# A change to a kernel

A Trainium2 kernel in raw Bass. Each change is traced through the code before it is run; then its result is given, and at the end why.

## The inputs

From the reference program:

~~~python
D_MODEL = 1024
BATCH = 1
SEQ = 1024
DEPTH = 1
D_MIX = D_MODEL
NSA_HEADS = 8
NSA_KV_HEADS = 2
NSA_HEAD_DIM = 64
NSA_WIDTH = NSA_HEADS * NSA_HEAD_DIM
NSA_KV_WIDTH = NSA_KV_HEADS * NSA_HEAD_DIM
CMP_LEN = 32
CMP_STRIDE = 16
CMP_HIDDEN = 2 * NSA_HEAD_DIM
SLC_BLOCK = 64
SLC_TOPN = 16
WINDOW = 512
Q_BLOCK = 128
HG_HEADS = 4
HG_KEY_DIM = 128
HG_VAL_DIM = 128
HG_WIDTH = HG_HEADS * HG_VAL_DIM
HG_CHUNK = 64
ROPE_THETA = 500000.0
ROT_DIM = NSA_HEAD_DIM // 4
D_FF = 4 * D_MODEL
EPS = 1e-6
NEG = -1e30
IN_SPLITS = (NSA_WIDTH, NSA_KV_WIDTH, NSA_KV_WIDTH, NSA_KV_WIDTH, NSA_KV_WIDTH,
             NSA_KV_WIDTH, NSA_KV_WIDTH, NSA_HEADS * 3,
             HG_HEADS * HG_KEY_DIM, HG_HEADS * HG_KEY_DIM, HG_WIDTH, HG_WIDTH)
D_IN = sum(IN_SPLITS)
kernel_name = 'hymba_nsa_hgrn2_block'
_drawn_inputs = setup_inputs
def setup_inputs(seed: int = 0) -> dict:
    key = jax.random.key(seed)
    ks = jax.random.split(key, 18)
    f32 = jnp.float32
    def w(k, shape, fan_in):
        return jax.random.normal(k, shape, f32) * fan_in ** -0.5
    def gain(k, shape):
        return 1.0 + 0.02 * jax.random.normal(k, shape, f32)
    L = DEPTH
    return {
        'x': jax.random.normal(ks[0], (BATCH, SEQ, D_MODEL), f32),
        'attn_norm': gain(ks[1], (L, D_MODEL)),
        'w_in': w(ks[2], (L, D_MODEL, D_IN), D_MODEL),
        'q_norm': gain(ks[3], (L, NSA_HEAD_DIM)),
        'k_norm': gain(ks[4], (L, NSA_HEAD_DIM)),
        'cmp_pe_k': 0.02 * jax.random.normal(ks[5], (L, CMP_LEN, NSA_HEAD_DIM), f32),
        'cmp_w1_k': w(ks[6], (L, CMP_LEN * NSA_HEAD_DIM, CMP_HIDDEN), CMP_LEN * NSA_HEAD_DIM),
        'cmp_w2_k': w(ks[7], (L, CMP_HIDDEN, NSA_HEAD_DIM), CMP_HIDDEN),
        'cmp_pe_v': 0.02 * jax.random.normal(ks[8], (L, CMP_LEN, NSA_HEAD_DIM), f32),
        'cmp_w1_v': w(ks[9], (L, CMP_LEN * NSA_HEAD_DIM, CMP_HIDDEN), CMP_LEN * NSA_HEAD_DIM),
        'cmp_w2_v': w(ks[10], (L, CMP_HIDDEN, NSA_HEAD_DIM), CMP_HIDDEN),
        'nsa_out_norm': gain(ks[11], (L, NSA_WIDTH)),
        'hgrn_lb': 0.5 * jax.random.normal(ks[12], (L + 1, HG_HEADS * HG_KEY_DIM), f32),
        'hgrn_out_norm': gain(ks[13], (L, HG_VAL_DIM)),
        'w_out': w(ks[14], (L, D_MIX, D_MODEL), D_MIX),
        'mlp_norm': gain(ks[15], (L, D_MODEL)),
        'w_mlp_in': w(ks[16], (L, D_MODEL, D_FF), D_MODEL),
        'w_mlp_out': w(ks[17], (L, D_FF, D_MODEL), D_FF),
    }
def setup_inputs(seed=0):
    import zlib
    import numpy as np
    out = dict(_drawn_inputs(seed))
    spreads = {}
    factors = {'attn_norm': 3.052,
     'q_norm': 7.249,
     'k_norm': 8.0,
     'cmp_pe_k': 47.903,
     'nsa_out_norm': 36.96,
     'hgrn_out_norm': 7.829,
     'mlp_norm': 11.148,
     'cmp_pe_v': 8.0}
    for name, (base, spread) in spreads.items():
        noise = np.random.default_rng([zlib.crc32(name.encode()), seed]).standard_normal(out[name].shape)
        drawn = base * np.exp(spread * noise) if base else spread * noise
        out[name] = __import__('jax').numpy.asarray(drawn.astype(out[name].dtype))
    for name, factor in factors.items():
        out[name] = (out[name] * factor).astype(out[name].dtype)
    return out
~~~

## The kernel

This version passes the check below. Parts that the changes do not touch are left out, as marked.

~~~python
import numpy as np
import concourse.bass as bass
from concourse import mybir
F32 = mybir.dt.float32
F32R = mybir.dt.float32r
BF16 = mybir.dt.bfloat16
I32 = mybir.dt.int32
ALU = mybir.AluOpType
ACT = mybir.ActivationFunctionType
AX = mybir.AxisListType.X
P = 128
S = 1024
D = 1024
NT = S // P
KC = D // P
NH, NG, DK = 8, 2, 64
HPG = NH // NG
CMP_LEN, CMP_STRIDE = 32, 16
NCMP = (S - CMP_LEN) // CMP_STRIDE + 1
NCP = NCMP + 1
WIN_T = 512 // P
HH = 4
FF = 4096
BW = 512
EPS = 1e-6
NEG = -1e30
Q0, KC0, VC0, KS0, VS0, KW0, VW0, GT0 = 0, 512, 640, 768, 896, 1024, 1152, 1280
NSAW = 1304
HQ0, HI0 = NSAW, NSAW + 1024
NHEADCOL = KW0 // DK + NG
TAIL = NSAW - 2 * BW
LEVELS = [64, 32, 16, 8, 4, 2, 1]
NF = FF // BW
def as_bf16(a):
    return np.ascontiguousarray((a.view(np.uint32) >> 16).astype(np.uint16))
# ... lines 36 to 41 left out
    eye = np.eye(P, dtype=np.float32)
# ... lines 43 to 59 left out
    def __init__(self, sem):
        self.sem, self.base, self.n = sem, 0, 0
    def mark(self, ins):
        self.n += 1
        return ins.then_inc(self.sem, 1)
    def now(self):
        return self.base + self.n
    def wait(self, eng):
        eng.wait_ge(self.sem, self.now())
    def enter(self, trip, per):
        self.start, self.per = self.base + self.n, per
        self.base, self.n = trip * per + self.start, 0
    def leave(self, trips):
        assert self.n == self.per, (self.n, self.per)
        self.base, self.n = self.start + trips * self.per, 0
# ... lines 75 to 115 left out
    def place(self):
        last = [-1] * S_BANKS
        self.banks, self.before = [], []
        for j, (kind, _, _, tiles) in enumerate(self.items):
            choices = [[b] for b in range(S_BANKS)] if len(tiles) <= 4 else [[b, b + 1] for b in range(S_BANKS - 1)]
            mine = min(choices, key=lambda c: (any(self.output_near(last[b], j) for b in c), max(last[b] for b in c)))
            self.banks.append(mine)
            self.before.append([last[b] for b in mine if last[b] >= 0])
            for b in mine:
                last[b] = j
    def output_near(self, u, j):
        near = u >= 0 and self.items[u][0] == "cmp" and j < u + AHEAD + 3
        return near
    def pair(self, j):
        hh, k = divmod(j, self.per_head)
        return NT * hh + (k - 1) // 2
    def pair_end(self, n):
        return (NT + 1) * (n // NT) + 2 + n % NT
    def _prep(self, hh):
        self.prep[hh] = [len(self.groups), len(self.groups) + 1]
        for half in range(2):
            self.groups.append(dict(item=None, hh=hh, half=half, n=4))
PREP_AT = 9
PT_SLOTS = 10
P_SLOTS = 4
AHEAD = 3
S_BANKS = 4
T_BANK = 4
O_BANK = 6
D_SLOTS, E_SLOTS, X_SLOTS = 4, 3, 4
A_BANKS = (0, 1, 5, 6)
def program(nc, x, attn_norm, w_in, q_norm, k_norm, cmp_pe_k, cmp_w1_k, cmp_w2_k, cmp_pe_v, cmp_w1_v,
# ... lines 148 to 151 left out
    def sb(name, shape, dt, offset=None):
        if offset is None:
            n = 2 if dt == BF16 else 4
            for k in shape[1:]:
                n *= k
            n = (n + 31) // 32 * 32
            offset = at["small"]
            at["small"] += n
        return nc.alloc_sbuf_tensor_at(name, list(shape), dt, offset=base + offset)
    HT_H = sb("hT_high", [P, KC, S], F32R, 0)
    HT_L = sb("hT_low", [P, KC, S], F32R, 32768)
    RING = 4
# ... lines 164 to 166 left out
    NSA_AT, FM_AT, HV_AT = 90112, 131840, 164608
# ... lines 168 to 172 left out
    gain_row = sb("attn_gain", [P, D], F32, FM_AT + 8192)
    junk = sb("squares", [P, 2, D], F32, FM_AT + 12288)
    sq = sb("head_squares", [P, 2, NHEADCOL * DK], F32, HV_AT)
    rtmp = sb("rope_products", [P, 4, 14 * 8], F32, HV_AT + 9216)
    hsum, hrs_a, hrs_t, hrstd = (sb(n, [P, NT, 20], F32, HV_AT + 11264 + 640 * i)
                                 for i, n in enumerate(("h_sums", "h_rsqrt_a", "h_rsqrt_t", "h_rstd")))
    w1 = sb("cmp_w1", [P, 2, CMP_LEN, P], F32, HV_AT)
    kcab = sb("cmp_tokens", [P, 2, S], F32)
    KS_H = sb("k_high", [P, 2, NG, S], F32R, 0)
    KS_L = sb("k_low", [P, 2, NG, S], F32R, 16384)
    QT = sb("q_stack", [P, 2, S], F32R, 32768)
    probs = sb("probs", [P, P_SLOTS, S], F32, 65536)
    pT = sb("probs_T", [P, PT_SLOTS, BW], F32, 40960)
    masks = sb("masks", [P, 3 * P], BF16, 61440)
    cmask = sb("cmask", [P, NT * NCP], BF16, 62464)
    cdiff = sb("cmp_diff", [P, BW], F32, 81920)
    stage = sb("stage", [P, 2, NT, 2, DK], F32, 197376)
    hk = sb("hgrn_k", [P, NT, BW], F32, 0)
    hlf = sb("hgrn_logf", [P, 2, 2 * BW], F32, 16384)
    hE = sb("hgrn_exp", [P, E_SLOTS, BW], F32, 16384)
    hK0 = sb("hgrn_k0", [P, BW], F32, 22528)
    hX = sb("hgrn_kq", [P, X_SLOTS, BW], F32, 24576)
    hD = sb("hgrn_diff", [P, D_SLOTS, BW], F32, 32768)
# ... lines 196 to 213 left out
    eye = sb("eye", [P, P], F32)
    qg = sb("q_gain", [P, DK], F32)
    kg = sb("k_gain", [P, DK], F32)
    gates = sb("gates", [P, NT, 24], F32)
    valid = sb("valid", [P, NT], F32)
    ssq, rs_a, rs_t, rstd = (sb(n, [P, 64], F32) for n in ("sums_of_squares", "rsqrt_a", "rsqrt_t", "rstd"))
    eps = sb("eps", [P, 1], F32)
    pe_sb = sb("pe_rows", [CMP_LEN, 2, 2, DK], F32, 197376)
    peT = sb("peT", [P, 2, CMP_LEN], F32)
    lb_rows = sb("lb_rows", [2 * HH, P], F32, 197376 + 1024)
    negmax = sb("negmax", [P, 34], F32, 63488)
    rsums = sb("row_sums", [P, 2, NT, 2], F32, 63648)
    coef = sb("coef", [P, 2, NT, 2], F32, 63776)
    cmx = sb("cmp_max", [P, 3, NT], F32, 63904)
    lb = sb("lb", [P, 6, HH], F32)
    w2 = sb("cmp_w2", [P, 2, 2, DK], F32)
    kc_H = sb("cmp_k_high", [P, NG, NCP], F32R)
    kc_L = sb("cmp_k_low", [P, NG, NCP], F32R)
    vc = sb("cmp_v", [P, 2, NG, DK], F32)
    assert base + at["small"] <= nc.sbuf_usable_end, (base, at["small"], nc.sbuf_usable_end)
    ps = nc.alloc_psum_tensor("ps", [P, 8, BW], F32)
    ps_bf = None
    def sem(name):
        return nc.alloc_semaphore(name)
# ... lines 238 to 258 left out
    prep_done = sem("prep_done")
    c2_loaded = sem("cmp_w1_loaded")
    m_loaded = sem("masks_loaded")
    smallT = sem("pe_and_lb_transposed")
    smallT_out = sem("pe_and_lb_out")
    tokT_done = sem("cmp_tokens_transposed")
    tok_pe = sem("cmp_tokens_pe")
    hid_full = sem("cmp_hidden_full")
    hid_sig = sem("cmp_hidden_sigmoid")
    hid_step = sem("cmp_hidden_step")
    hid_ready = sem("cmp_hidden_ready")
    cmp_full = sem("cmp_full")
    cmp_high = sem("cmp_high")
# ... lines 272 to 317 left out
    sqd = sem("hidden_squared")
    h_high = sem("hidden_high_ready")
    h_low = sem("hidden_low_ready")
    m2_full = sem("mlp_out_full")
    out_sent = sem("out_sent")
    waits_passed = [sem("pool_waits_passed"), sem("dve_waits_passed")]
    NCONST = 14
    def stand_alone(eng):
        eng.sem_inc(waits_passed[eng is nc.vector])
    chunk_no = {"sp": 0, "pool": 0, "pe": 0}
    def load_chunk(eng, n, j, src, width=BW, first=False):
        if not first:
            eng.wait_ge(w_split, n + j - RING + 1)
        eng.dma_start(w_raw[:, j % RING, 0:width], src).then_inc(w_loaded[j % RING], 16)
    def split_chunk(eng, n, n4, j, width=BW, first=False):
        s = j % RING
        eng.wait_ge(w_loaded[s], (n4 + j // RING + 1) * 16)
        if not first:
            eng.wait_ge(w_used, n + j - RING + 1)
        stand_alone(eng)
        eng.tensor_copy(w_high[:, s, 0:width], w_raw[:, s, 0:width]).then_inc(w_highs, 1)
        eng.wait_ge(w_highs, n + j + 1)
        eng.tensor_tensor(w_low[:, s, 0:width], w_raw[:, s, 0:width],
                          w_high[:, s, 0:width].bitcast(F32), ALU.subtract).then_inc(w_split, 1)
    def three_passes(out_ap, a_hl, b_hl, first, last):
        ins = None
        for n, (i, j) in enumerate(((0, 0), (0, 1), (1, 0))):
            ins = nc.tensor.matmul(out_ap, a_hl[i], b_hl[j], start=first and n == 0, stop=last and n == 2)
        return ins
    def chunk_signals(ins, b, k, full):
        if b == 7:
            ins.then_inc(w_used, 1)
        elif k == KC - 1:
            ins.then_inc(full, 1)
    def rows_chunk(pe, n, j, width, full, bank_free=None):
        s, k = j % RING, j % KC
        pe.wait_ge(w_split, n + j + 1)
        for t in range(NT):
            if k == 0 and bank_free is not None:
                bank_free(t)
            a = [h[:, k, t * P:(t + 1) * P] for h in (HT_H, HT_L)]
            b = [w[:, s, 0:width] for w in (w_high, w_low)]
            chunk_signals(three_passes(ps[:, t, 0:width], a, b, k == 0, k == KC - 1), t, k, full)
    def cols_chunk(pe, n, j, full, bank_free=None):
        s, k = j % RING, j % KC
        pe.wait_ge(w_split, n + j + 1)
        for b in range(8):
            c, half = divmod(b, 2)
            if k == 0 and bank_free is not None:
                bank_free(b)
            a = [w[:, s, c * P:(c + 1) * P] for w in (w_high, w_low)]
            r = [h[:, k, half * BW:(half + 1) * BW] for h in (HT_H, HT_L)]
            chunk_signals(three_passes(ps[:, b, :], a, r, k == 0, k == KC - 1), b, k, full)
    def transpose_rows(pe, r, t, src):
        pe.wait_ge(rows_ready, NT * r + t + 1)
        for j in range(2):
            n = 2 * t + j
            if n >= 4:
                pe.wait_ge(rows_low, 16 * r + n - 3)
            for q in range(4):
                c = 4 * j + q
                ins = nc.tensor.transpose(ps[:, n % 4, q * P:(q + 1) * P], src[:, t % 2, c * P:(c + 1) * P], eye[:])
            ins.then_inc(rowsT_done, 1)
    def hT_slice(h, j, t):
        return h[:, 4 * j:4 * j + 4, t * P:(t + 1) * P]
    def bank4(b):
        return ps[:, b, :].rearrange("p (q c) -> p q c", q=4)
    def high_half(act, r, n, j, t):
        act.wait_ge(rowsT_done, 16 * r + n + 1)
        nc.scalar.activation(hT_slice(HT_H, j, t), bank4(n % 4), ACT.Copy).then_inc(rows_high, 1)
    def low_half(dve, r, n, j, t):
        dve.wait_ge(rows_high, 16 * r + n + 1)
        nc.vector.tensor_tensor(hT_slice(HT_L, j, t), bank4(n % 4), hT_slice(HT_H, j, t).bitcast(F32),
                                ALU.subtract).then_inc(rows_low, 1)
    def high_rows(act, r, t):
        for j in range(2):
            high_half(act, r, 2 * t + j, j, t)
    def low_rows(dve, r, t):
        for j in range(2):
            low_half(dve, r, 2 * t + j, j, t)
# ... lines 398 to 401 left out
    def cols_of(a, b):
        return [x[:, a:b] for x in norm_bufs]
    def root_act(act, bufs, width):
        sums, _, log, root = bufs
        n = roots["act"] = roots["act"] + 1
        act.activation(log, sums, ACT.Ln, bias=eps[:, 0:1], scale=1.0 / width).then_inc(logs_ready, 1)
        act.wait_ge(logs_ready, n)
        act.activation(root, log, ACT.Exp, scale=-0.5).then_inc(root_ready, 1)
# ... lines 410 to 418 left out
        vnorm.mark(dve.tensor_scalar(t, t, -0.5, 1.5, ALU.mult, ALU.add))
        vnorm.wait(dve)
        vnorm.mark(dve.tensor_tensor(r, r, t, ALU.mult))
        vnorm.wait(dve)
    hid2 = nsa[:, 0, KC0:KC0 + 2 * P]
    hid_e = nsa[:, 1, KC0:KC0 + P].rearrange("p (g n) -> p g n", g=NG)[:, :, 0:NCMP]
    hid_ps = ps[:, 5:7, 0:NCMP]
    it = Items()
    def key_stack(tensor, m):
        return tensor[:, m // 4, (m // 2) % 2, (m % 2) * BW:(m % 2 + 1) * BW]
    def stack_half(pe, m, slot, half):
        for q in range(4):
            ins = nc.tensor.transpose(ps[:, T_BANK + m % 2, q * P:(q + 1) * P],
                                      stage[:, slot, 4 * half + q, :, :].rearrange("p a d -> p (a d)"), eye[:])
        ins.then_inc(t_full, 1)
    def scores_view(j):
        w = len(it.items[j][3]) * P
        b = it.banks[j]
        return ps[:, b[0], 0:w] if w <= BW else ps[:, b[0]:b[0] + 2, 0:w // 2]
    def pt_free(eng, m, ib):
        n = it.groups[m]["ptn"] - PT_SLOTS
        if n >= 0:
            old = [u for u in it.groups if u.get("ptn") == n][0]
            eng.wait_ge(pv_done, ib + (old["item"] + 1))
    def tree_halves(ap, b):
        v = ap.rearrange("p (n c) -> p n c", c=2 * b)
        return v[:, :, 0:b], v[:, :, b:2 * b]
    def per_head(ap):
        return ap.rearrange("p (h t) -> p h t", h=HH)
# ... lines 448 to 452 left out
    W_OUT_AT = 8 * len(blocks)
    MLP_AT = W_OUT_AT + 16
    with nc.Block() as block:
        @block.sync
        def _(sp):
            for t in range(NT):
                sp.dma_start(x_in[:, t, :], x[0, t * P:(t + 1) * P, :]).then_inc(x_loaded[t], 16)
            for j in range(KC):
                load_chunk(sp, 0, j, w_in0[j * P:(j + 1) * P, 2 * BW:NSAW], TAIL, first=j < RING)
            for pair, col0 in enumerate((0, HQ0, HI0)):
                if pair == 2:
                    sp.wait_ge(prep_done, 1)
                    for kv, w in enumerate((cmp_w1_k, cmp_w1_v)):
                        for a in range(2):
                            sp.dma_start(w1[a * DK:(a + 1) * DK, kv, :, :], w[0].rearrange("(j d) h -> d j h", d=DK))\
                                .then_inc(c2_loaded, 16)
                with sp.Fori(0, 2) as i:
                    n = (i + (1 + 2 * pair)) * KC
                    for j in range(KC):
                        load_chunk(sp, n, j, w_in0[j * P:(j + 1) * P, bass.ds(i * BW + col0, BW)])
            sp.wait_ge(w_used, 8 * len(blocks))
            sp.dma_start(masks[:], c_masks.bitcast(BF16)).then_inc(m_loaded, 16)
            sp.dma_start(cmask[:], c_cmask.bitcast(BF16)).then_inc(m_loaded, 16)
            sp.wait_ge(o_free, 72)
            sp.dma_start(tree[:, :, :].rearrange("p n t -> p (n t)"), c_tree).then_inc(t_loaded, 16)
            sp.dma_start(ngain, nsa_out_norm[0].partition_broadcast(P)).then_inc(g_loaded, 16)
            sp.dma_start(hgain, hgrn_out_norm[0].partition_broadcast(P)).then_inc(g_loaded, 16)
            for blk in range(2):
                for k in range(KC):
                    if blk == 0 and k == RING:
                        sp.wait_ge(st_ready, NT + 1)
                        for t in range(NT):
                            sp.dma_start(x1[:, t, :], x[0, t * P:(t + 1) * P, :]).then_inc(x2_loaded, 16)
                    load_chunk(sp, W_OUT_AT, blk * KC + k, w_out[0, k * P:(k + 1) * P, blk * BW:(blk + 1) * BW])
            sp.wait_ge(rows_ready, 2 * NT)
            sp.dma_start(gain2[:], mlp_norm[0].partition_broadcast(P)).then_inc(g2_loaded, 16)
            with sp.Fori(0, NF) as i:
                for j in range(KC):
# ... lines 491 to 495 left out
            for t in range(NT):
                sp.wait_ge(res_out, 16 * (NF + 1) - NT + t + 1)
                sp.dma_start(out[0, t * P:(t + 1) * P, :], x1[:, t, :]).then_inc(out_sent, 16)
            sp.wait_ge(out_sent, 16 * NT)
        @block.gpsimd
        def _(pool):
# ... lines 502 to 510 left out
            def stage_head(n, slot, src):
                pool.tensor_copy(stage[:, slot, :, :, :], src.unsqueeze(2).to_broadcast([P, NT, 2, DK])).then_inc(stage_ready, 1)
            pool.wait_ge(hid_full, 2)
            for n in range(4):
                if n >= 2:
# ... lines 516 to 532 left out
            for n in range(4):
                f2 = fm[:, 1, 2 * n:2 * n + 2, :, :].rearrange("p c h t -> p (c h t)")
                pool.tensor_scalar(hk[:, 2 * n:2 * n + 2, :].rearrange("p c x -> p (c x)"), f2, -1.0, 1.0,
                                   ALU.mult, ALU.add).then_inc(k_done, 1)
            pool.wait_ge(bc_done, 4)
            with pool.Fori(0, NT) as c:
# ... lines 539 to 559 left out
        @block.scalar
        def _(act):
            for dst, src in ((rope[:, :, :], c_rope.rearrange("(t p) c -> p t c", p=P)), (eye[:], c_eye),
                             (valid[:], c_valid),
                             (gain_row[:], attn_norm[0].partition_broadcast(P)),
                             (qg[:], q_norm[0].partition_broadcast(P)), (kg[:], k_norm[0].partition_broadcast(P)),
                             (pe_sb[:, 0, 0, :], cmp_pe_k[0]), (pe_sb[:, 0, 1, :], cmp_pe_k[0]),
                             (pe_sb[:, 1, 0, :], cmp_pe_v[0]), (pe_sb[:, 1, 1, :], cmp_pe_v[0]),
                             (w2[:, 0, 0, :], cmp_w2_k[0]), (w2[:, 0, 1, :], cmp_w2_k[0]),
                             (w2[:, 1, 0, :], cmp_w2_v[0]), (lb_rows[:], hgrn_lb.rearrange("l (h d) -> (l h) d", d=P))):
                act.dma_start(dst, src).then_inc(c_loaded, 16)
            act.wait_ge(pool_set, 1)
            for g in range(2):
                for t in range(4 * g, 4 * g + 4):
# ... lines 574 to 581 left out
            for t in range(4, NT):
                high_rows(act, 0, t)
            def evacuate(b, blk, dst, func=ACT.Copy):
                if b < 7:
                    act.wait_ge(proj_full, blk * 7 + b + 1)
                else:
                    act.wait_ge(w_used, (blk + 1) * KC)
                act.activation(dst, ps[:, b, 0:dst.shape[-1]] if len(dst.shape) == 2 else
                               ps[:, b, :].rearrange("p (c t) -> p c t", t=P), func).then_inc(proj_out, 1)
# ... lines 591 to 595 left out
            for t in range(NT):
# ... lines 597 to 600 left out
                act.activation(sq[:, t % 2, :], nsa[:, t, 0:NHEADCOL * DK], ACT.Square).then_inc(sq_ready, 1)
            act.activation(gates[:, :, :], nsa[:, :, GT0:NSAW], ACT.Sigmoid).then_inc(gates_done, 1)
            act.wait_ge(sq_summed, NT)
            root_act(act, head_bufs, DK)
            for i, func in enumerate((ACT.Silu, ACT.Sigmoid)):
                for b in range(8):
                    c, half = divmod(b, 2)
                    evacuate(b, i + 3, fm[:, i, 4 * half:4 * half + 4, c, :], func)
            act.wait_ge(smallT, 1)
            act.activation(peT[:, :, :].rearrange("p a j -> p (a j)"), ps[:, 0, 0:2 * CMP_LEN], ACT.Copy).then_inc(smallT_out, 1)
            act.activation(lb[:, 0:2, :].rearrange("p a h -> p (a h)"), ps[:, 0, 64:64 + 2 * HH], ACT.Copy).then_inc(smallT_out, 1)
            act.wait_ge(hid_step, 3)
            act.activation(lb[:, 2:4, :], lb[:, 2:4, :], ACT.Exp).then_inc(lb_exp, 1)
            for kv in range(2):
                act.wait_ge(hid_full, kv + 1)
                act.activation(hid_e, hid_ps, ACT.Sigmoid).then_inc(hid_sig, 1)
                act.wait_ge(cmp_full, kv + 1)
                if kv == 0:
                    act.activation(kc_H[:, :, :].rearrange("p g n -> p (g n)"), ps[:, 0, 0:P], ACT.Copy).then_inc(cmp_high, 1)
            act.wait_ge(pool_set, 2)
            for a in range(2):
                act.activation(vc[a * DK:(a + 1) * DK, a, :, :].rearrange("p g d -> p (g d)"),
                               ps[a * DK:(a + 1) * DK, 7, 0:P], ACT.Copy).then_inc(cmp_high, 1)
            for i, func in enumerate((ACT.Copy, ACT.Silu)):
                for t in range(NT):
                    evacuate(t, i + 5, hv[:, i, t, :], func)
            for m in range(8):
                act.wait_ge(t_full, m + 1)
                act.activation(key_stack(KS_H, m), ps[:, T_BANK + m % 2, :], ACT.Copy).then_inc(t_act, 1)
            def att_act(g, pr):
                i = g * 2 + pr
                tb, ab, ib = i * len(it.groups) + 8, i * it.n_act + 8, i * len(it.items)
                def prep(hh):
                    for half, m in enumerate(it.prep[hh]):
                        act.wait_ge(t_full, tb + (m + 1))
                        act.activation(QT[:, hh, half * BW:(half + 1) * BW], ps[:, T_BANK + m % 2, :], ACT.Copy).then_inc(t_act, 1)
                def exponentials(j):
                    kind, hh, t, tiles = it.items[j]
                    act.wait_ge(max_done, ib + (j + 1))
                    act.wait_ge(t_full, tb + (it.of[j - P_SLOTS][-1] + 1 if j >= P_SLOTS else 0))
                    if kind == "cmp":
                        act.activation(probs[:, j % P_SLOTS, 0:BW], cdiff[:], ACT.Exp).then_inc(exp_done, 1)
# ... lines 643 to 655 left out
                for j in range(len(it.items)):
                    if j == PREP_AT:
                        prep(1)
                    for m in it.of[j]:
                        if it.groups[m]["act"]:
                            act.wait_ge(t_full, tb + (m + 1))
                            pt_free(act, m, ib)
                            n = it.groups[m]["n"] * P
                            act.activation(pT[:, it.groups[m]["pt"], 0:n], ps[:, T_BANK + m % 2, 0:n], ACT.Copy).then_inc(t_act, 1)
                    if j + 2 < len(it.items):
                        exponentials(j + 2)
# ... lines 667 to 681 left out
            with act.Fori(0, NT) as c:
# ... lines 683 to 690 left out
                act.wait_ge(st_ready, c + 1)
                act.activation(hK0[:], hk[:, bass.ds(c, 1), :].rearrange("p a x -> p (a x)"), ACT.Copy).then_inc(k0_ready, 1)
                act.wait_ge(de_ready, c + 1)
                act.activation(hEe[:, 1, :], hDe[:], ACT.Exp).then_inc(ee_ready, 1)
# ... lines 695 to 725 left out
                def high(b):
                    act.wait_ge(sqd, i * 8 + (b + 1))
                    c, half = divmod(b, 2)
                    act.activation(h1_H[:, c, half * BW:(half + 1) * BW], relu2[:, b % 4, :], ACT.Copy).then_inc(h_high, 1)
# ... lines 730 to 739 left out
        def _(dve):
            dve.wait_ge(c_loaded, 16 * NCONST)
            def rows(t):
                if t >= 2:
                    dve.wait_ge(rowsT_done, 2 * (t - 1))
                dve.scalar_tensor_tensor(row[:, t % 2, :], x_in[:, t, :], rstd[:, t:t + 1], gain_row[:],
                                         ALU.mult, ALU.mult).then_inc(rows_ready, 1)
# ... lines 747 to 753 left out
            for t in range(NT):
                dve.wait_ge(sq_ready, t + 1)
                dve.tensor_reduce(hsum[:, t, 0:NHEADCOL],
                                  sq[:, t % 2, :].rearrange("p (h d) -> p h d", d=DK), AX, ALU.add).then_inc(sq_summed, 1)
            st = Steps(prep_step)
            st.mark(dve.tensor_scalar(qg[:], qg[:], DK ** -0.5, None, ALU.mult))
# ... lines 760 to 794 left out
            hs = Steps(hid_step)
            dve.wait_ge(smallT_out, 2)
            hs.mark(dve.tensor_tensor(lb[:, 4, :], lb[:, 0, :], lb[:, 1, :], ALU.max))
            hs.wait(dve)
            hs.mark(dve.tensor_tensor(lb[:, 2, :], lb[:, 0, :], lb[:, 4, :], ALU.subtract))
            hs.mark(dve.tensor_tensor(lb[:, 3, :], lb[:, 1, :], lb[:, 4, :], ALU.subtract))
            dve.wait_ge(lb_exp, 1)
            hs.mark(dve.tensor_tensor(lb[:, 4, :], lb[:, 2, :], lb[:, 3, :], ALU.add))
            hs.wait(dve)
            hs.mark(dve.reciprocal(lb[:, 4, :], lb[:, 4, :]))
            hs.wait(dve)
            hs.mark(dve.tensor_tensor(lb[:, 0, :], lb[:, 2, :], lb[:, 4, :], ALU.mult))
            hs.wait(dve)
            hs.mark(dve.tensor_scalar(lb[:, 1, :], lb[:, 0, :], -1.0, 1.0, ALU.mult, ALU.add))
            for kv in range(2):
                for b in range(2):
                    dve.wait_ge(tokT_done, 2 * kv + b + 1)
                    if kv and not b:
                        dve.wait_ge(hid_full, 1)
                    for half in range(2):
                        pe16 = peT[:, kv, 16 * half:16 * half + 16].unsqueeze(1).to_broadcast([P, BW // 16, 16])
                        dve.tensor_tensor(kcab[:, half, b * BW:(b + 1) * BW].rearrange("p (n j) -> p n j", j=16),
                                          ps[:, 1 + 2 * kv + b, :].rearrange("p (n j) -> p n j", j=16), pe16, ALU.add)\
                            .then_inc(tok_pe, 1)
                if kv == 0:
                    dve.wait_ge(tokT_done, 4)
                    hs.mark(dve.memset(hid2, 0.0))
                dve.wait_ge(hid_sig, kv + 1)
                hs.wait(dve)
                if kv:
                    dve.wait_ge(cmp_full, 1)
                dve.tensor_tensor(hid2.rearrange("p (g a n) -> p g a n", g=NG, a=2)[:, :, :, 0:NCMP],
                                  hid_ps.unsqueeze(2).to_broadcast([P, NG, 2, NCMP]),
                                  hid_e.unsqueeze(2).to_broadcast([P, NG, 2, NCMP]), ALU.mult).then_inc(hid_ready, 1)
                if kv == 0:
                    dve.wait_ge(cmp_high, 1)
                    dve.tensor_tensor(kc_L[:, :, :].rearrange("p g n -> p (g n)"), ps[:, 0, 0:P],
                                      kc_H[:, :, :].rearrange("p g n -> p (g n)").bitcast(F32), ALU.subtract).then_inc(cmp_low, 1)
            dve.wait_ge(proj_out, 40)
            for h in range(HH):
# ... lines 835 to 840 left out
            def att_dve(g, pr):
                i = g * 2 + pr
                tb, ab, vb, ib = i * len(it.groups) + 8, i * it.n_act + 8, i * it.n_dve + 8, i * len(it.items)
                def prep(hh):
                    for half, m in enumerate(it.prep[hh]):
                        dve.wait_ge(t_act, ab + it.groups[m]["act_after"])
                        q = QT[DK:P, hh, half * BW:(half + 1) * BW]
                        dve.tensor_tensor(q, ps[DK:P, T_BANK + m % 2, :], q.bitcast(F32), ALU.subtract).then_inc(t_dve, 1)
                def maximum(j):
# ... lines 850 to 859 left out
                    dve.tensor_tensor(cdiff[:].rearrange("p (t n) -> p t n", n=NCP), sv,
                                      cmx[:, 0, :].unsqueeze(2).to_broadcast([P, NT, NCP]), ALU.subtract).then_inc(max_done, 1)
                def finalize(j):
                    kind, hh, t, tiles = it.items[j]
# ... lines 864 to 867 left out
                    if kind == "cmp":
# ... lines 869 to 875 left out
                        dve.tensor_tensor(y, ps[:, it.banks[j][0], :].rearrange("p (t d) -> p t d", d=DK),
                                          cmx[:, 2, :].unsqueeze(2).to_broadcast([P, NT, DK]), ALU.mult).then_inc(o_free, 1)
                        return
                    y = nsa[:, t, bass.ds(ycol, DK)]
# ... lines 880 to 895 left out
                for j in range(len(it.items)):
# ... lines 897 to 901 left out
                    if kind == "cmp":
                        dve.wait_ge(exp_done, ib + (j + 1))
                        dve.tensor_reduce(cmx[:, 1, :], probs[:, j % P_SLOTS, 0:BW].rearrange("p (t n) -> p t n", n=NCP),
                                          AX, ALU.add).then_inc(csum_done, 1)
                    for m in it.of[j]:
                        if it.groups[m]["dve"]:
# ... lines 908 to 934 left out
            with dve.Fori(0, NT) as c:
# ... lines 936 to 939 left out
                def merge(u):
                    dve.wait_ge(A_full, c * 8 + (u + 1))
                    if u:
                        dve.wait_ge(A_merged, c * 8 + u)
                    stand_alone(dve)
                    dve.copy_predicated(per_head(hA[:]), tree[:, u, :].unsqueeze(1).to_broadcast([P, HH, P]),
                                        per_head(ps[:, A_BANKS[u % len(A_BANKS)], :])).then_inc(A_merged, 1)
# ... lines 947 to 965 left out
                for h in range(HH):
                    cols = slice(h * P, (h + 1) * P)
                    ins = dve.scalar_tensor_tensor(hst[:, cols], hst[:, cols], hEe[:, 0, (h + 1) * P - 1:(h + 1) * P],
                                                   ps[:, 4, cols], ALU.mult, ALU.add)
                    ins.then_inc(st_ready, 1) if h == HH - 1 else sst.mark(ins)
            sst.leave(NT)
            mx.leave(NT)
# ... lines 973 to 984 left out
            def add_banks(full, count, used, half):
                for t in range(NT):
                    if t < 7:
                        dve.wait_ge(full, count + (t + 1))
                    else:
                        dve.wait_ge(w_used, used)
                    xs = x1[:, t, half * BW:(half + 1) * BW]
                    dve.tensor_tensor(xs, ps[:, t, :], xs, ALU.add).then_inc(res_out, 1)
            dve.wait_ge(x2_loaded, 16 * NT)
            for half in range(2):
# ... lines 995 to 1009 left out
                def low(b):
                    dve.wait_ge(h_high, i * 8 + (b + 1))
                    c, half = divmod(b, 2)
                    cols = slice(half * BW, (half + 1) * BW)
                    dve.tensor_tensor(h1_L[:, c, cols], relu2[:, b % 4, :], h1_H[:, c, cols].bitcast(F32), ALU.subtract)\
                        .then_inc(h_low, 1)
# ... lines 1016 to 1024 left out
        def _(pe):
            pe.wait_ge(c_loaded, 16 * NCONST)
            for t in range(NT):
                transpose_rows(pe, 0, t, row)
            def compress_pe(pe):
                pe.wait_ge(proj_out, 40)
                for kv in range(2):
                    nc.tensor.transpose(ps[:, 0, kv * CMP_LEN:(kv + 1) * CMP_LEN], pe_sb[:, kv, :, :].rearrange("j a d -> j (a d)"),
                                        eye[0:CMP_LEN, 0:CMP_LEN])
                nc.tensor.transpose(ps[:, 0, 64:64 + 2 * HH], lb_rows[:], eye[0:2 * HH, 0:2 * HH]).then_inc(smallT, 1)
                pe.wait_ge(prep_done, 1)
                for kv in range(2):
                    for t in range(NT):
                        ins = nc.tensor.transpose(ps[:, 1 + 2 * kv + t // 4, (t % 4) * P:(t % 4 + 1) * P],
                                                  nsa[:, t, KC0 + kv * P:KC0 + (kv + 1) * P], eye[:])
                        if t % 4 == 3:
                            ins.then_inc(tokT_done, 1)
                pe.wait_ge(c2_loaded, 64)
                for kv in range(2):
                    pe.wait_ge(tok_pe, 4 * (kv + 1))
                    if kv:
                        pe.wait_ge(hid_ready, 1)
                    for j in range(CMP_LEN):
                        for g in range(NG):
                            rows = slice(g * DK, (g + 1) * DK)
                            half, jj = divmod(j, 16)
                            off = 16 * half + jj
                            ins = nc.tensor.matmul(ps[:, 5 + g, 0:NCMP], w1[rows, kv, j, :],
                                                   kcab[rows, half, off:off + 16 * (NCMP - 1) + 1:16],
                                                   start=j == 0, stop=j == CMP_LEN - 1)
                    ins.then_inc(hid_full, 1)
                    pe.wait_ge(hid_ready, kv + 1)
                    h2 = hid2.rearrange("p (g a n) -> p g a n", g=NG, a=2)
                    if kv == 0:
                        nc.tensor.matmul(ps[:, 0, 0:P].rearrange("p (g n) -> p g n", g=NG), w2[:, 0, :, :].rearrange("p a d -> p (a d)"),
                                         h2[:, :, 0, :], start=True, stop=True).then_inc(cmp_full, 1)
                    else:
                        for g in range(NG):
                            ins = nc.tensor.matmul(ps[:, 7, g * DK:(g + 1) * DK], h2[:, g, :, :].rearrange("p a n -> p (a n)"),
                                                   w2[:, 1, 0, :], start=True, stop=True)
                        ins.then_inc(cmp_full, 1)
                pe.wait_ge(cmp_high, 3)
                pe.wait_ge(cmp_low, 1)
# ... lines 1068 to 1070 left out
            def freed(blk):
                return lambda b: pe.wait_ge(proj_out, (blk - 1) * 8 + (b + 1))
            for pair in range(3):
                if pair == 2:
# ... lines 1075 to 1094 left out
                def bank_free(m):
                    if m < 2:
                        pe.wait_ge(t_act, ab)
                        pe.wait_ge(t_dve, vb)
                        return
                    u = it.groups[m - 2]
                    if u["act"]:
                        pe.wait_ge(t_act, ab + u["act_after"])
                    if u["dve"]:
                        pe.wait_ge(t_dve, vb + u["dve_after"])
                def prep(hh):
                    pe.wait_ge(stage_ready, i * 2 + (4 + hh + 1))
                    for half, m in enumerate(it.prep[hh]):
                        bank_free(m)
                        stack_half(pe, m, hh, half)
# ... lines 1110 to 1148 left out
                def transposes(j):
                    pe.wait_ge(exp_done, ib + (j + 1))
                    for m in it.of[j]:
                        bank_free(m)
                        u = it.groups[m]
                        for q in range(u["n"]):
                            ins = nc.tensor.transpose(ps[:, T_BANK + m % 2, q * P:(q + 1) * P],
                                                      probs[:, j % P_SLOTS, (u["first"] + q) * P:(u["first"] + q + 1) * P], eye[:])
                        ins.then_inc(t_full, 1)
# ... lines 1158 to 1198 left out
                def product(u, lhs, rhs):
                    for h in range(HH):
                        ins = nc.tensor.matmul(ps[:, A_BANKS[u % len(A_BANKS)], h * P:(h + 1) * P], lhs(h), rhs(h),
                                               start=True, stop=True)
                    ins.then_inc(A_full, 1)
# ... lines 1204 to 1273 left out
_INS = ["x", "attn_norm", "w_in", "q_norm", "k_norm", "cmp_pe_k", "cmp_w1_k", "cmp_w2_k", "cmp_pe_v", "cmp_w1_v",
        "cmp_w2_v", "nsa_out_norm", "hgrn_lb", "hgrn_out_norm", "w_out", "mlp_norm", "w_mlp_in", "w_mlp_out"]
def kernel(**inputs):
# ... lines 1277 to 1284 left out
    for name, a in data.items():
        arrays[f"in_{name}_dram"] = a
        args.append(nc.dram_tensor(f"in_{name}_dram", a.shape, _mybir.dt.from_np(a.dtype), kind="ExternalInput").ap())
    out = nc.dram_tensor("out_0_dram", (1, S, D), _mybir.dt.float32, kind="ExternalOutput").ap()
# ... lines 1289 to 1292 left out
~~~

## The check

Each version is built for the chip and then run in the instruction-level simulator with its race detector on. The run must end, and the outputs must be finite and agree with the reference within bounds. A version can fail by a data race, a semaphore race, a deadlock, NaN or inf, wrong values, a read of memory that it has not written, or a refusal by the build. The simulator fills memory that was never written with NaN and refuses most reads of bytes that still belong to an earlier tile.

## Change 1, to the kernel above

~~~diff
--- before.py
+++ after.py
@@ -18,6 +18,7 @@
 CMP_LEN, CMP_STRIDE = 32, 16
 NCMP = (S - CMP_LEN) // CMP_STRIDE + 1
 NCP = NCMP + 1
+CMP_STEPS = CMP_LEN // 2
 WIN_T = 512 // P
 HH = 4
 FF = 4096
@@ -176,8 +177,8 @@
     rtmp = sb("rope_products", [P, 4, 14 * 8], F32, HV_AT + 9216)
     hsum, hrs_a, hrs_t, hrstd = (sb(n, [P, NT, 20], F32, HV_AT + 11264 + 640 * i)
                                  for i, n in enumerate(("h_sums", "h_rsqrt_a", "h_rsqrt_t", "h_rstd")))
-    w1 = sb("cmp_w1", [P, 2, CMP_LEN, P], F32, HV_AT)
-    kcab = sb("cmp_tokens", [P, 2, S], F32)
+    w1 = sb("cmp_w1", [P, 2, CMP_STEPS, P], F32, HV_AT)
+    pairs = sb("cmp_tokens", [P, 2, NG, S // 2 + CMP_STEPS], F32, HV_AT + 16384)
     KS_H = sb("k_high", [P, 2, NG, S], F32R, 0)
     KS_L = sb("k_low", [P, 2, NG, S], F32R, 16384)
     QT = sb("q_stack", [P, 2, S], F32R, 32768)
@@ -186,7 +187,7 @@
     masks = sb("masks", [P, 3 * P], BF16, 61440)
     cmask = sb("cmask", [P, NT * NCP], BF16, 62464)
     cdiff = sb("cmp_diff", [P, BW], F32, 81920)
-    stage = sb("stage", [P, 2, NT, 2, DK], F32, 197376)
+    stage = sb("stage", [P, 2, NT, 2, DK], F32)
     hk = sb("hgrn_k", [P, NT, BW], F32, 0)
     hlf = sb("hgrn_logf", [P, 2, 2 * BW], F32, 16384)
     hE = sb("hgrn_exp", [P, E_SLOTS, BW], F32, 16384)
@@ -218,13 +219,13 @@
     valid = sb("valid", [P, NT], F32)
     ssq, rs_a, rs_t, rstd = (sb(n, [P, 64], F32) for n in ("sums_of_squares", "rsqrt_a", "rsqrt_t", "rstd"))
     eps = sb("eps", [P, 1], F32)
-    pe_sb = sb("pe_rows", [CMP_LEN, 2, 2, DK], F32, 197376)
-    peT = sb("peT", [P, 2, CMP_LEN], F32)
+    pe_sb = sb("pe_rows", [CMP_STEPS, 2, P], F32, 197376)
     lb_rows = sb("lb_rows", [2 * HH, P], F32, 197376 + 1024)
     negmax = sb("negmax", [P, 34], F32, 63488)
     rsums = sb("row_sums", [P, 2, NT, 2], F32, 63648)
     coef = sb("coef", [P, 2, NT, 2], F32, 63776)
     cmx = sb("cmp_max", [P, 3, NT], F32, 63904)
+    cbias = sb("cmp_bias", [P, 2], F32)
     lb = sb("lb", [P, 6, HH], F32)
     w2 = sb("cmp_w2", [P, 2, 2, DK], F32)
     kc_H = sb("cmp_k_high", [P, NG, NCP], F32R)
@@ -262,7 +263,8 @@
     smallT = sem("pe_and_lb_transposed")
     smallT_out = sem("pe_and_lb_out")
     tokT_done = sem("cmp_tokens_transposed")
-    tok_pe = sem("cmp_tokens_pe")
+    tok_pairs = sem("cmp_token_pairs")
+    cb_ready = sem("cmp_bias_ready")
     hid_full = sem("cmp_hidden_full")
     hid_sig = sem("cmp_hidden_sigmoid")
     hid_step = sem("cmp_hidden_step")
@@ -321,7 +323,7 @@
     m2_full = sem("mlp_out_full")
     out_sent = sem("out_sent")
     waits_passed = [sem("pool_waits_passed"), sem("dve_waits_passed")]
-    NCONST = 14
+    NCONST = 12
     def stand_alone(eng):
         eng.sem_inc(waits_passed[eng is nc.vector])
     chunk_no = {"sp": 0, "pool": 0, "pe": 0}
@@ -422,7 +424,14 @@
         vnorm.wait(dve)
     hid2 = nsa[:, 0, KC0:KC0 + 2 * P]
     hid_e = nsa[:, 1, KC0:KC0 + P].rearrange("p (g n) -> p g n", g=NG)[:, :, 0:NCMP]
-    hid_ps = ps[:, 5:7, 0:NCMP]
+    CW = NCMP + 2
+    hid_all = [ps[:, 5 + kv, 0:NG * CW].rearrange("p (g n) -> p g n", g=NG) for kv in range(2)]
+    hid_ps = [h[:, :, 0:NCMP] for h in hid_all]
+    def pair_tokens(eng_copy, kv, b):
+        for g in range(NG):
+            for a in range(2):
+                eng_copy(pairs[a * DK:(a + 1) * DK, kv, g, b * BW // 2:(b + 1) * BW // 2],
+                         ps[g * DK:(g + 1) * DK, 1 + 2 * kv + b, a:BW:2]).then_inc(tok_pairs, 1)
     it = Items()
     def key_stack(tensor, m):
         return tensor[:, m // 4, (m // 2) % 2, (m % 2) * BW:(m % 2 + 1) * BW]
@@ -463,9 +472,7 @@
                 if pair == 2:
                     sp.wait_ge(prep_done, 1)
                     for kv, w in enumerate((cmp_w1_k, cmp_w1_v)):
-                        for a in range(2):
-                            sp.dma_start(w1[a * DK:(a + 1) * DK, kv, :, :], w[0].rearrange("(j d) h -> d j h", d=DK))\
-                                .then_inc(c2_loaded, 16)
+                        sp.dma_start(w1[:, kv, :, :], w[0].rearrange("(s p) h -> p s h", p=P)).then_inc(c2_loaded, 16)
                 with sp.Fori(0, 2) as i:
                     n = (i + (1 + 2 * pair)) * KC
                     for j in range(KC):
@@ -563,8 +570,8 @@
                              (valid[:], c_valid),
                              (gain_row[:], attn_norm[0].partition_broadcast(P)),
                              (qg[:], q_norm[0].partition_broadcast(P)), (kg[:], k_norm[0].partition_broadcast(P)),
-                             (pe_sb[:, 0, 0, :], cmp_pe_k[0]), (pe_sb[:, 0, 1, :], cmp_pe_k[0]),
-                             (pe_sb[:, 1, 0, :], cmp_pe_v[0]), (pe_sb[:, 1, 1, :], cmp_pe_v[0]),
+                             (pe_sb[:, 0, :], cmp_pe_k[0].rearrange("(s a) d -> s (a d)", a=2)),
+                             (pe_sb[:, 1, :], cmp_pe_v[0].rearrange("(s a) d -> s (a d)", a=2)),
                              (w2[:, 0, 0, :], cmp_w2_k[0]), (w2[:, 0, 1, :], cmp_w2_k[0]),
                              (w2[:, 1, 0, :], cmp_w2_v[0]), (lb_rows[:], hgrn_lb.rearrange("l (h d) -> (l h) d", d=P))):
                 act.dma_start(dst, src).then_inc(c_loaded, 16)
@@ -607,13 +614,21 @@
                     c, half = divmod(b, 2)
                     evacuate(b, i + 3, fm[:, i, 4 * half:4 * half + 4, c, :], func)
             act.wait_ge(smallT, 1)
-            act.activation(peT[:, :, :].rearrange("p a j -> p (a j)"), ps[:, 0, 0:2 * CMP_LEN], ACT.Copy).then_inc(smallT_out, 1)
+            pe_rows = ps[:, 0, 0:2 * CMP_STEPS].rearrange("p (k s) -> p k s", k=2).unsqueeze(2).to_broadcast([P, 2, NG, CMP_STEPS])
+            act.activation(pairs[:, :, :, S // 2:], pe_rows, ACT.Copy).then_inc(smallT_out, 1)
             act.activation(lb[:, 0:2, :].rearrange("p a h -> p (a h)"), ps[:, 0, 64:64 + 2 * HH], ACT.Copy).then_inc(smallT_out, 1)
             act.wait_ge(hid_step, 3)
             act.activation(lb[:, 2:4, :], lb[:, 2:4, :], ACT.Exp).then_inc(lb_exp, 1)
             for kv in range(2):
+                act.wait_ge(tokT_done, 2 * kv + 1)
+                pair_tokens(lambda o, i: act.activation(o, i, ACT.Copy), kv, 0)
+            for kv in range(2):
                 act.wait_ge(hid_full, kv + 1)
-                act.activation(hid_e, hid_ps, ACT.Sigmoid).then_inc(hid_sig, 1)
+                act.activation(cbias[:, kv:kv + 1], hid_all[kv][:, 0, CW - 1:CW], ACT.Copy).then_inc(cb_ready, 1)
+                act.wait_ge(cb_ready, kv + 1)
+                if kv:
+                    act.wait_ge(hid_ready, 1)
+                act.activation(hid_e, hid_ps[kv], ACT.Sigmoid, bias=cbias[:, kv:kv + 1]).then_inc(hid_sig, 1)
                 act.wait_ge(cmp_full, kv + 1)
                 if kv == 0:
                     act.activation(kc_H[:, :, :].rearrange("p g n -> p (g n)"), ps[:, 0, 0:P], ACT.Copy).then_inc(cmp_high, 1)
@@ -807,25 +822,18 @@
             hs.wait(dve)
             hs.mark(dve.tensor_scalar(lb[:, 1, :], lb[:, 0, :], -1.0, 1.0, ALU.mult, ALU.add))
             for kv in range(2):
-                for b in range(2):
-                    dve.wait_ge(tokT_done, 2 * kv + b + 1)
-                    if kv and not b:
-                        dve.wait_ge(hid_full, 1)
-                    for half in range(2):
-                        pe16 = peT[:, kv, 16 * half:16 * half + 16].unsqueeze(1).to_broadcast([P, BW // 16, 16])
-                        dve.tensor_tensor(kcab[:, half, b * BW:(b + 1) * BW].rearrange("p (n j) -> p n j", j=16),
-                                          ps[:, 1 + 2 * kv + b, :].rearrange("p (n j) -> p n j", j=16), pe16, ALU.add)\
-                            .then_inc(tok_pe, 1)
-                if kv == 0:
-                    dve.wait_ge(tokT_done, 4)
-                    hs.mark(dve.memset(hid2, 0.0))
+                dve.wait_ge(tokT_done, 2 * kv + 2)
+                pair_tokens(dve.tensor_copy, kv, 1)
+            hs.mark(dve.memset(hid2, 0.0))
+            for kv in range(2):
                 dve.wait_ge(hid_sig, kv + 1)
                 hs.wait(dve)
                 if kv:
                     dve.wait_ge(cmp_full, 1)
-                dve.tensor_tensor(hid2.rearrange("p (g a n) -> p g a n", g=NG, a=2)[:, :, :, 0:NCMP],
-                                  hid_ps.unsqueeze(2).to_broadcast([P, NG, 2, NCMP]),
-                                  hid_e.unsqueeze(2).to_broadcast([P, NG, 2, NCMP]), ALU.mult).then_inc(hid_ready, 1)
+                for a in range(2):
+                    ins = dve.scalar_tensor_tensor(hid2.rearrange("p (g a n) -> p g a n", g=NG, a=2)[:, :, a, 0:NCMP],
+                                                   hid_ps[kv], cbias[:, kv:kv + 1], hid_e, ALU.add, ALU.mult)
+                    ins.then_inc(hid_ready, 1) if a else hs.mark(ins)
                 if kv == 0:
                     dve.wait_ge(cmp_high, 1)
                     dve.tensor_tensor(kc_L[:, :, :].rearrange("p g n -> p (g n)"), ps[:, 0, 0:P],
@@ -1029,8 +1037,8 @@
             def compress_pe(pe):
                 pe.wait_ge(proj_out, 40)
                 for kv in range(2):
-                    nc.tensor.transpose(ps[:, 0, kv * CMP_LEN:(kv + 1) * CMP_LEN], pe_sb[:, kv, :, :].rearrange("j a d -> j (a d)"),
-                                        eye[0:CMP_LEN, 0:CMP_LEN])
+                    nc.tensor.transpose(ps[:, 0, kv * CMP_STEPS:(kv + 1) * CMP_STEPS], pe_sb[:, kv, :],
+                                        eye[0:CMP_STEPS, 0:CMP_STEPS])
                 nc.tensor.transpose(ps[:, 0, 64:64 + 2 * HH], lb_rows[:], eye[0:2 * HH, 0:2 * HH]).then_inc(smallT, 1)
                 pe.wait_ge(prep_done, 1)
                 for kv in range(2):
@@ -1039,20 +1047,15 @@
                                                   nsa[:, t, KC0 + kv * P:KC0 + (kv + 1) * P], eye[:])
                         if t % 4 == 3:
                             ins.then_inc(tokT_done, 1)
-                pe.wait_ge(c2_loaded, 64)
+                pe.wait_ge(c2_loaded, 32)
+                pe.wait_ge(smallT_out, 1)
                 for kv in range(2):
-                    pe.wait_ge(tok_pe, 4 * (kv + 1))
-                    if kv:
-                        pe.wait_ge(hid_ready, 1)
-                    for j in range(CMP_LEN):
-                        for g in range(NG):
-                            rows = slice(g * DK, (g + 1) * DK)
-                            half, jj = divmod(j, 16)
-                            off = 16 * half + jj
-                            ins = nc.tensor.matmul(ps[:, 5 + g, 0:NCMP], w1[rows, kv, j, :],
-                                                   kcab[rows, half, off:off + 16 * (NCMP - 1) + 1:16],
-                                                   start=j == 0, stop=j == CMP_LEN - 1)
+                    pe.wait_ge(tok_pairs, 16 if kv else 12)
+                    for n in range(CMP_STEPS):
+                        ins = nc.tensor.matmul(hid_all[kv], w1[:, kv, n, :], pairs[:, kv, :, n:n + 8 * (CW - 1) + 1:8],
+                                               start=n == 0, stop=n == CMP_STEPS - 1)
                     ins.then_inc(hid_full, 1)
+                for kv in range(2):
                     pe.wait_ge(hid_ready, kv + 1)
                     h2 = hid2.rearrange("p (g a n) -> p g a n", g=NG, a=2)
                     if kv == 0:
~~~

### Trace

1. The hunks in order.
   - CMP_STEPS = 16.
   - `w1` shrinks to [P,2,16,P]. `kcab` becomes `pairs` [P,2,2,528] at HV_AT+16384. `stage` moves to the small area.
   - `pe_sb` becomes [16,2,128], `peT` goes, `cbias` [P,2] arrives.
   - Semaphore `tok_pe` goes; `tok_pairs` and `cb_ready` come. NCONST goes from 14 to 12.
   - Hidden outputs become `ps[:, 5 + kv, 0:130]`, and `pair_tokens` is added.
   - SP loads `w1` with two DMAs; ACT loads pe rows with two.
   - ACT writes the pe columns of `pairs`, copies tokens for b=0, and copies the bias. The sigmoid takes that bias.
   - DVE copies tokens for b=1, memsets `hid2`, and uses two `scalar_tensor_tensor`.
   - PE transposes 16-row pe tiles, runs 16 steps of K=128, and issues both hidden groups before both output products.

2. Space. `w1` is 2·16·128·4 = 16384 bytes, so it ends where `pairs` starts. `pairs` is 2·2·528·4 = 8448 bytes, ending at HV_AT+24832 = 189440, below 197376. The small area gains `stage` (8192) and `cbias` (32 after rounding) and loses `kcab` (8192) and `peT` (256), so it shrinks. `sq`, `rtmp` and the `h_*` sums end at HV_AT+13824, under `w1`, whose load still waits `prep_done`. The pe rows occupy 1024 bytes and `lb_rows` follows at +1024.

3. Constants. The list on ACT now has rope, eye, valid, gain, qg, kg, two pe, three w2 and lb_rows: 12, which agrees with NCONST. `c2_loaded` gets 2·16 = 32, which agrees with PE's wait.

4. Indices. Row `(s p)` of the weights with p = 64a+d is token j = 2s+a. `pair_tokens` puts token 2s+a of group g on partitions 64a.., column s, 256 columns per bank. Window k starts at token 16k, pair 8k. Step n reads columns n, n+8, …, n+512, 65 of them (CW = 65). For k = 62, n = 15 the column is 511, the last token pair. For k = 63, n = 8..15 it reads pe columns 512..519; those are written, and output column 63 is unused. For k = 64 it reads 512+n, the pe pair, so column 64 sums to the pe bias. The slice end is at most 528. The output of 130 fp32 fits one bank.

5. Is every byte of `pairs` written before PE reads it? Columns 512.. are written by `act.activation(pairs[:, :, :, S // 2:], pe_rows, ...)`, the first `smallT_out` increment, and PE waits `smallT_out` 1. Columns 0..511 depend on `tok_pairs`; step 9 takes that up.

6. PSUM banks. ACT reads bank 1 after `tokT_done` 1 and bank 3 after 3; DVE reads bank 2 after 2 and bank 4 after 4. PE fills them in the order 1, 2, 3, 4, so no bank is shared by two engines. Bank 5 is read by ACT, then by DVE after `hid_sig` 1, while PE writes bank 6. In bank 0, PE's product waits `hid_ready` 1, which DVE reaches only after `smallT_out` 2. The Trainium skill's PSUM page makes same-bank access by two engines a collision; the waits keep them apart.

7. `hid2`, `hid_e` and `cbias`. The memset follows DVE's wait on `tokT_done` 4, so PE has finished reading those nsa columns. `hid_step` reaches 7 with lb, 8 with the memset, 9 after the first a=0 op; ACT's wait for 3 is unaffected. DVE's kv=1 write waits `cmp_full` 1. ACT's second `hid_e` write waits `hid_ready` 1, raised by the a=1 op. Does that cover the a=0 read? The skill's PSUM page calls the VectorE queue strict FIFO, and the printed `hst` loop already signals only on its last op. `cbias` is fenced on ACT by `cb_ready` and for DVE by `hid_sig`. (h+b)·sigmoid(h+b) equals the former value. The DVE op has one PSUM tensor, one SBUF tensor and one [P,1] scalar, which is legal.

8. Could the engines wait in a circle? DVE needs `smallT_out` 2 and `lb_exp`; ACT needs `hid_step` 3, which DVE raises first. Both then need only `tokT_done`, which PE raises before waiting on `tok_pairs`. ACT's `cmp_full` 1 needs `hid_ready` 1, which needs `hid_sig` 1, already issued. PE's kv=1 hidden group needs only `tok_pairs` 16. There is no cycle. Pool's `hid_full` 2 arrives earlier than before; a visible reason for it is `stage` over `pe_sb`, and the rest of that block is partly left out.

9. `tok_pairs`. Each `pair_tokens` call raises it four times. ACT calls it for (0,0) and (1,0), total 8; DVE calls it for (0,1) and (1,1), total 8. PE waits `16 if kv else 12`. The wait of 16 needs everything. What meets 12? It may be ACT 8 + DVE 4, ACT 4 + DVE 8, or any split between, such as 6 + 6. By arithmetic, ACT gives at least 4 and DVE at least 4 in every split, and each engine's four kv=0 copies come first, so the data for kv=0 has landed in all of them.

10. Does anything order the two engines' increments? ACT's second call waits only `tokT_done` 3 and DVE's second only `tokT_done` 4. Neither engine waits for the other's copies, and neither waits for PE to pass 12. So the increments with which DVE or ACT passes from kv=0 to kv=1 are unordered against each other and against the wait: on one schedule ACT's (1,0) increments complete the 12, on another DVE's (1,1) ones do. That is a wait that different increments can meet, although the values read are right.

11. Does the passing code contain such a wait? The printed shared counters avoid it. `t_act` and `t_dve` are separate, `cmp_high` and `cmp_low` are separate, `w_loaded` and `x_loaded` have one semaphore per slot or tile, and `c_loaded` and `c2_loaded` are awaited at their full totals. The removed `tok_pe` was raised by DVE alone, so its partial wait of 4 had one possible meaning. The wait of 12 is the only printed partial wait on a count raised by two unsynchronised engines.

12. Weighing. Layout, indices, bias, banks and waits on `hid2` all close. The values should be right, and no unordered data access is found. What remains is `pe.wait_ge(tok_pairs, 12)`, fed by ACT and DVE without order between them; it stands on every schedule as a property of the program. The forecast is a semaphore race there. The doubt is whether the detector accepts the counting argument of step 9, in which case the version would pass.

Verdict before the run: it fails with a semaphore race (chance of passing: 36 in 100).

### Result

The version failed with a semaphore race.

~~~text
SemaphoreRace: PE (I-4691) waits for semaphore $137 cmp_token_pairs >= 12, which can be met by Activation (I-1563) (incremented it to 1), Activation (I-1564) (incremented it to 2), Activation (I-1565) (incremented it to 3), Activation (I-1566) (incremented it to 4), Activation (I-1568) (incremented it to 5), Activation (I-1569) (incremented it to 6), Activation (I-1570) (incremented it to 7), Activation (I-1571) (incremented it to 8), DVE (I-2573) (incremented it to 9), DVE (I-2574) (incremented it to 10), DVE (I-2575) (incremented it to 11), DVE (I-2576) (incremented it to 12) and also by Activation (I-1563) (incremented it to 1), Activation (I-1564) (incremented it to 2), Activation (I-1565) (incremented it to 3), Activation (I-1566) (incremented it to 4), DVE (I-2573) (incremented it to 9), DVE (I-2574) (incremented it to 10), DVE (I-2575) (incremented it to 11), DVE (I-2576) (increme
~~~

## Trying a fix

Steps 9, 10 and 12 found this. PE (I-4691) is `pe.wait_ge(tok_pairs, 16 if kv else 12)` at kv=0; the cut message's sets are Activation's eight plus DVE's four, and Activation's four plus at least four of DVE's. One semaphore per kv, awaited at its full 8, keeps the early start.

~~~diff
--- before.py
+++ after.py
@@ -264,5 +264,5 @@
     smallT_out = sem("pe_and_lb_out")
     tokT_done = sem("cmp_tokens_transposed")
-    tok_pairs = sem("cmp_token_pairs")
+    tok_pairs = [sem("cmp_token_pairs_k"), sem("cmp_token_pairs_v")]
     cb_ready = sem("cmp_bias_ready")
     hid_full = sem("cmp_hidden_full")
@@ -432,5 +432,5 @@
             for a in range(2):
                 eng_copy(pairs[a * DK:(a + 1) * DK, kv, g, b * BW // 2:(b + 1) * BW // 2],
-                         ps[g * DK:(g + 1) * DK, 1 + 2 * kv + b, a:BW:2]).then_inc(tok_pairs, 1)
+                         ps[g * DK:(g + 1) * DK, 1 + 2 * kv + b, a:BW:2]).then_inc(tok_pairs[kv], 1)
     it = Items()
     def key_stack(tensor, m):
@@ -1051,5 +1051,5 @@
                 pe.wait_ge(smallT_out, 1)
                 for kv in range(2):
-                    pe.wait_ge(tok_pairs, 16 if kv else 12)
+                    pe.wait_ge(tok_pairs[kv], 8)
                     for n in range(CMP_STEPS):
                         ins = nc.tensor.matmul(hid_all[kv], w1[:, kv, n, :], pairs[:, kv, :, n:n + 8 * (CW - 1) + 1:8],
~~~

Each semaphore now receives four increments from ACT and four from DVE and nothing else, so only one set meets 8. The kv=0 matmuls still need no kv=1 copy, and no new cycle arises. One more semaphore is allocated. The remaining risk is a fault that the first stop hid, such as the a=0 product signalled to PE only through the a=1 op, or a left-out use of the bytes under `pairs`. Chance of passing: 84 in 100.

The patched version passed the check.

The pass confirms that the race on the PE wait is gone and that the relocated buffers and the two-op product satisfy the check; the version was not run on a chip. The patch cures the fault and gives up only one semaphore more. The forecast's "still need no kv=1 copy" is false in its "still": kv=0 makes 4 + 4 = 8 increments, so the old 12 needed four from kv=1; 8 needs none.

## Why change 1 failed

The rule that decides: an increment that a wait did not count is safe when it is ordered after the wait, or after the increments that the wait counted. In the passing kernel `tok_pe` was raised by DVE alone, so queue order gave its partial wait of 4 one meaning.

Only the checker objects: the data was already covered. Any 12 holds at least 4 from each engine, and each engine's first four are its kv=0 copies. The skill's PSUM page states that ScalarE and VectorE queues are strict FIFO and that engine-attached updates fire on completion. Behaviour on a chip: not run.

The trace in hindsight. Steps 9 and 10 decided it, and both hold.

Step 7 is false where it says "the printed `hst` loop already signals only on its last op": the first three ops carry `sst.mark(ins)`, and only `st_ready` is kept for the last. Its FIFO ground is unaffected.

Step 11's "only printed partial wait" leans on left-out lines: `split_chunk` takes its engine as an argument, and its calls are not printed. Step 8's reason for Pool's `hid_full` wait is a guess.

The result settles step 12's doubt: the counting argument does not satisfy the detector. The patched version's pass supports the closed steps on layout and `hid2`, in the simulator.

To carry over. When equal increments of one semaphore come from sources that nothing orders against each other, as after a change that splits one producer's work between two engines, check each partial wait on it: every increment that the wait does not count must be ordered after the wait or after the increments that it counts. If some increment among such equal ones is ordered after neither, different mixes can meet the wait. The checker here rejects that even where counting shows that the needed data has landed.
